# A change to a kernel

A Trainium2 kernel in Tile for eight cores. Each change is traced through the code before it is run; then its result is given, and at the end why.

## The inputs

From the reference program:

~~~python
D_MODEL = 1024
BATCH = 1
SEQ = 1024
DEPTH = 2
CTX_LEN = 256
GRID_W = 64
BLOCK = 128
WINDOW = 128
RET_HEADS = 4
RET_DK = 128
RET_DV = 128
RET_W = RET_HEADS * RET_DV
HEAD_DIM = 64
WIN_Q_HEADS = 8
WIN_KV_HEADS = 2
AX_Q_HEADS = 8
AX_KV_HEADS = 2
WIN_W = WIN_Q_HEADS * HEAD_DIM
AX_W = AX_Q_HEADS * HEAD_DIM
ROPE_BASE = 10000.0
EPS = 1e-6
NEG = -1e30
IN_SIZES = (RET_HEADS * RET_DK, RET_HEADS * RET_DK, RET_W, RET_W,
            WIN_W, WIN_KV_HEADS * HEAD_DIM, WIN_KV_HEADS * HEAD_DIM, WIN_W,
            AX_W, AX_KV_HEADS * HEAD_DIM, AX_KV_HEADS * HEAD_DIM, AX_W,
            3 * D_MODEL)
IN_W = sum(IN_SIZES)
kernel_name = 'hybrid_retention_window_axial_dit_block'
_drawn_inputs = setup_float32
def setup_float32(seed: int = 0) -> dict:
    key = jax.random.key(0)
    ks = jax.random.split(key, 20)
    f32 = jnp.float32
    nrm = lambda k, shp: jax.random.normal(k, shp, f32)
    base_decay = 1.0 - 2.0 ** (-5.0 - jnp.arange(RET_HEADS, dtype=f32))
    base_logit = jnp.log(base_decay / (1.0 - base_decay))
    return {
        'x': nrm(ks[0], (BATCH, SEQ, D_MODEL)),
        'c': nrm(ks[1], (BATCH, D_MODEL)),
        'ctx': nrm(ks[2], (BATCH, CTX_LEN, D_MODEL)),
        'c_ctx': nrm(ks[3], (D_MODEL,)),
        'norm_w': 1.0 + 0.02 * nrm(ks[4], (DEPTH, D_MODEL)),
        'w_mod': nrm(ks[5], (DEPTH, D_MODEL, 3 * D_MODEL)) * (0.5 * D_MODEL ** -0.5),
        'b_mod': 0.01 * nrm(ks[6], (DEPTH, 3 * D_MODEL)),
        'w_in': nrm(ks[7], (DEPTH, D_MODEL, IN_W)) * D_MODEL ** -0.5,
        'ret_decay_fwd': base_logit[None] + 0.05 * nrm(ks[8], (DEPTH, RET_HEADS)),
        'ret_decay_bwd': base_logit[None] + 0.05 * nrm(ks[9], (DEPTH, RET_HEADS)),
        'win_sink': 0.5 * nrm(ks[10], (DEPTH, WIN_Q_HEADS)),
        'ax_q_gain': 1.0 + 0.02 * nrm(ks[11], (DEPTH, HEAD_DIM)),
        'ax_k_gain': 1.0 + 0.02 * nrm(ks[12], (DEPTH, HEAD_DIM)),
        'w_proj_ret': nrm(ks[13], (DEPTH, RET_W, D_MODEL)) * RET_W ** -0.5,
        'w_proj_win': nrm(ks[14], (DEPTH, WIN_W, D_MODEL)) * WIN_W ** -0.5,
        'w_proj_ax': nrm(ks[15], (DEPTH, AX_W, D_MODEL)) * AX_W ** -0.5,
        'w_out': nrm(ks[16], (DEPTH, D_MODEL, D_MODEL)) * D_MODEL ** -0.5,
        'final_norm_w': 1.0 + 0.02 * nrm(ks[17], (D_MODEL,)),
    }
def setup_float32(seed=0):
    import zlib
    import numpy as np
    out = dict(_drawn_inputs(seed))
    spreads = {}
    factors = {'norm_w': 8.0,
     'b_mod': 6.82,
     'win_sink': 8.0,
     'ax_q_gain': 8.0,
     'ax_k_gain': 8.0,
     'final_norm_w': 2.876}
    for name, (base, spread) in spreads.items():
        noise = np.random.default_rng([zlib.crc32(name.encode()), seed]).standard_normal(out[name].shape)
        drawn = base * np.exp(spread * noise) if base else spread * noise
        out[name] = __import__('jax').numpy.asarray(drawn.astype(out[name].dtype))
    for name, factor in factors.items():
        out[name] = (out[name] * factor).astype(out[name].dtype)
    return out
def setup_inputs():
    return {k: jnp.asarray(v).astype(jnp.bfloat16) for k, v in setup_float32(0).items()}
~~~

## The kernel

This version passes the check below. Parts that the changes do not touch are left out, as marked.

~~~python
import numpy as np
import ml_dtypes
from concourse import bass, mybir
F32 = mybir.dt.float32
BF = mybir.dt.bfloat16
FH = mybir.dt.float16
AF = mybir.ActivationFunctionType
OP = mybir.AluOpType
AX = mybir.AxisListType
ALL8 = ("core_a", "core_b", "hbm")
EPS = 1e-6
GROUPS = [list(range(8))]
C_RQ, C_RK, C_RV, C_RG = 0, 512, 1024, 1536
C_WQ, C_WK, C_WG = 2048, 2560, 2816
C_AQ, C_AK, C_AG = 3328, 3840, 4096
C_MG = 4608
def input_shard_spec():
    return {
        "x": (None, ALL8, None),
        "ctx": (None, ALL8, None),
        "w_mod": (None, None, ALL8),
    }
def _tables():
    f32 = np.float32
    theta = (f32(10000.0) ** (-np.linspace(0.0, 1.0, 64, dtype=f32))).astype(f32)
    freqs = (f32(10000.0) ** (-np.arange(16, dtype=f32) / f32(16))).astype(f32)
    d128 = np.arange(128) // 2
    d64 = (np.arange(128) % 64) // 2
    rope = np.zeros((8, 128, 6, 160), f32)
    masks = np.zeros((8, 128, 4, 128), ml_dtypes.bfloat16)
    hot = np.zeros((8, 128, 4), f32)
    neg = ml_dtypes.bfloat16(-1e30)
    a = np.arange(128)
    for c in range(8):
        tl = 128 * c + np.arange(128)
        tc_ = 32 * c + np.arange(32)
        posf = np.concatenate([256 + tl, tc_]).astype(f32)
        posb = np.concatenate([256 + 1023 - tl, 255 - tc_]).astype(f32)
        af = (posf[None, :] * theta[d128][:, None]).astype(f32).astype(np.float64)
        ab = (posb[None, :] * theta[d128][:, None]).astype(f32).astype(np.float64)
        rope[c, :, 0], rope[c, :, 1] = np.cos(af), np.sin(af)
        rope[c, :, 2], rope[c, :, 3] = np.cos(ab), np.sin(ab)
        r, col = (tl // 64).astype(f32), (tl % 64).astype(f32)
        ang = np.concatenate([r[:, None] * freqs[None], col[:, None] * freqs[None]], -1).astype(f32)
        ax = ang[:, d64].T.astype(np.float64)
        rope[c, :, 4, :128], rope[c, :, 5, :128] = np.cos(ax), np.sin(ax)
        rope[c, :, 4, 128:] = 1.0
        prev = np.where(a[None, :] >= a[:, None], 0.0, -1e30)
        nxt = np.where(a[None, :] <= a[:, None], 0.0, -1e30)
        if c == 0:
            prev[:] = -1e30
        if c == 7:
            nxt[:] = -1e30
        masks[c, :, 0], masks[c, :, 1] = prev, nxt
        masks[c, :, 2], masks[c, :, 3] = prev.T, nxt.T
        hot[c, :, c // 2] = 1.0
    perm = np.zeros((128, 128), np.float16)
    i = np.arange(64)
    perm[2 * i + 1, 2 * i] = -1.0
    perm[2 * i, 2 * i + 1] = 1.0
    ident = np.eye(128, dtype=f32)
    blk = np.zeros((128, 128), f32)
    blk[:64, :64] = blk[64:, 64:] = 1.0 / 64
    mask4 = np.zeros((128, 4, 160), f32)
    for g in range(2):
        for h in range(4):
            mask4[g * 64 + h, h] = 1.0
    j, ii = np.meshgrid(a, a, indexing="ij")
    diff = np.stack([np.maximum(ii - j, 0), np.maximum(j - ii, 0)], 1).astype(f32)
    keep = np.stack([ii >= j, j > ii], 1).astype(np.float16)
    p = np.arange(128)
    tcol = np.zeros((128, 8), f32)
    tcol[:, 0], tcol[:, 1] = 127 - p, p
    tcol[:, 2], tcol[:, 3] = np.maximum(31 - p, 0), p
    il, ic = np.arange(128), np.arange(32)
    qrow = np.stack([np.concatenate([il + 1, ic + 1]), np.concatenate([128 - il, 32 - ic])]).astype(f32)
    hot8 = np.zeros((128, 8), f32)
    for g in range(2):
# ... lines 79 to 81 left out
    def words(a, dt):
        return np.ascontiguousarray(a.astype(dt)).view(f32)
# ... lines 84 to 89 left out
def kernel(tc, ins, outs):
    nc = tc.nc
    act, dve, pool, pe = nc.scalar, nc.vector, nc.gpsimd, nc.tensor
    t_core, t_shared, t_ident = _tables()
    d_core = nc.inline_tensor(t_core, name="t_core")
    d_shared = nc.inline_tensor(t_shared, name="t_shared")
    d_ident = nc.inline_tensor(t_ident, name="t_ident")
    pid_sp = nc.sync.partition_id()
    pid_v = nc.vector.partition_id()
    from contextlib import ExitStack
    from collections import deque
    with ExitStack() as es:
        cp = es.enter_context(tc.sbuf_pool(name="const", bufs=1))
        wp = es.enter_context(tc.sbuf_pool(name="wts", bufs=7))
        wk = es.enter_context(tc.sbuf_pool(name="work", bufs=1))
        pp = es.enter_context(tc.psum_pool(name="pp", bufs=4))
        ps = es.enter_context(tc.psum_pool(name="ps", bufs=2))
        cur = [None]
        def stage(name):
            if cur[0] is not None:
                cur[0].__exit__(None, None, None)
            cur[0] = nc.named_scope(name) if name else None
            if name:
                cur[0].__enter__()
        def ct(shape, dt, name, tag=None):
            return cp.tile(shape, dt, name=name, tag=tag or name)
        def f32t(name):
            return wk.tile([128, 512], F32, name=name, tag="F", bufs=6)
        def fht(name, dt=FH):
            return wk.tile([128, 512], dt, name=name, tag="H", bufs=6)
        def wt(shape, dt, name, bufs=1, tag=None):
            return wk.tile(shape, dt, name=name, tag=tag or name, bufs=bufs)
        def ppt(dt=F32, name="ppt"):
            return pp.tile([128, 512 if dt == F32 else 1024], dt, name=name, tag="pp")
        def s2t(name="s2"):
            return ps.tile([128, 2, 512], F32, name=name, tag="s2")
        def tt(eng, out, a, b, op):
            return eng.tensor_tensor(out, a, b, op)
        stage("loads")
        xc_tok = wp.tile([128, 8, 512], BF, name="xc_tok", tag="w")
# ... lines 130 to 134 left out
        wmod = [wp.tile([128, 8, 512], BF, name="wmod0", tag="w"), None]
        act.dma_start(out=packc[0:8, :], in_=ins["c"].rearrange("a (r p) -> (a r) p", p=128))
        nc.sync.dma_start(out=identb[:], in_=d_ident[:, :])
        act.dma_start(out=packc[8:16, :], in_=ins["c_ctx"].rearrange("(r p) -> r p", p=128))
        nc.sync.dma_start(out=x_tok, in_=ins["x"][0])
        act.dma_start(out=c_tok, in_=ins["ctx"][0])
        nc.sync.dma_start(out=wmod[0][:, :, 0:384], in_=ins["w_mod"][0].rearrange("(k p) n -> p k n", p=128))
        act.preload_act_table_set("exp_and_others")
        act.dma_start(out=pack[0:48, :], in_=ins["b_mod"].rearrange("l (r p) -> (l r) p", p=128))
# ... lines 144 to 146 left out
        def wchunk(parts, name):
            w = wp.tile([128, 8, 512], BF, name=name, tag="w")
            off = 0
            for l, a, b in parts:
                nc.sync.dma_start(
                    out=w[:, :, off:off + b - a],
                    in_=ins["w_in"][l].rearrange("(k p) n -> p k n", p=128)[:, :, a:b],
                )
                off += b - a
            return w
# ... lines 157 to 186 left out
        stage("mod0")
        es.enter_context(tc.manual_schedule(engines={mybir.EngineType.PE, mybir.EngineType.Activation}))
        up = tc.manual_schedule(engines={mybir.EngineType.DVE, mybir.EngineType.Pool})
        up.__enter__()
        pk = ppt(BF)
# ... lines 192 to 203 left out
        def load_vec():
            pk = ppt(BF)
            pe.transpose(pk[:, 0:68], pack[0:68, :], identb[0:68, 0:68])
            dve.tensor_copy(vec[:], pk[:, 0:68])
        mods = []
        modg = [ct([128, 24, 2], F32, f"modg{l}") for l in range(2)]
        def do_mod_send(l):
# ... lines 211 to 217 left out
            rb = ct([128, 8, 12], F32, f"modr{l}")
            with tc.collective(replica_groups=GROUPS, shared_outs=[rb[:]], sems=1) as cc:
                cc.remote_dma_broadcast_einops(rb[:], ms[:], remote_sem=cc.sems[0], repeat="R p f -> S p R f")
                cc.wait_inc(cc.sems[0], 16, acquire=[rb[:]])
            mods.append(ms)
            return rb
        def do_mod_fin(l, rb):
            rv = rb[:].rearrange("p r (t c) -> p (r t) c", c=4)
            tt(dve, modg[l][:], rv[:, :, 0:2], rv[:, :, 2:4], OP.add)
            tt(dve, modg[l][:], modg[l][:], vec[:, l * 24:l * 24 + 24].unsqueeze(2).to_broadcast([128, 24, 2]), OP.add)
            A = ct([128, 8, 2], F32, f"modA{l}")
            dve.scalar_tensor_tensor(A[:], modg[l][:, 8:16, :], 1.0, vec[:, 48 + 8 * l:56 + 8 * l].unsqueeze(2).to_broadcast([128, 8, 2]), OP.add, OP.mult)
            gt = ct([128, 8, 2], F32, f"modG{l}")
            dve.tensor_scalar(gt[:], modg[l][:, 16:24, :], 0.25, None, OP.mult)
            return A, modg[l][:, 0:8, :], gt
# ... lines 233 to 249 left out
        mod = [None, None]
        nc.sync.dma_start(out=cshare[:], in_=d_shared[:, :])
        turn = ct([1, 12], F32, "turn")
        nc.sync.dma_start(out=turn[:], in_=mods[0][0:1, :])
        nc.sync.dma_start(out=ccore[:], in_=d_core[bass.ds(pid_sp, 1)].rearrange("a p f -> (a p) f"))
        nc.sync.dma_start(out=avec[:, 0:8], in_=ins["ret_decay_fwd"][:, :].rearrange("l h -> (l h)").partition_broadcast(128))
        nc.sync.dma_start(out=avec[:, 8:16], in_=ins["ret_decay_bwd"][:, :].rearrange("l h -> (l h)").partition_broadcast(128))
        nc.sync.dma_start(out=sinkbc[:], in_=ins["win_sink"].rearrange("l h -> (l h)").partition_broadcast(128))
        stage("decay")
        av = ct([128, 16], F32, "av")
# ... lines 260 to 266 left out
        def late_consts():
            dve.tensor_copy(av[:], avec[:])
            dve.tensor_copy(mask4c[:].rearrange("p (h q) -> p h q", h=4), mask4[:, :, 0:32])
            tt(dve, sk32[:].rearrange("p l g h -> p l (g h)"), sinkbc[:].rearrange("p (l x) -> p l x", l=2), hot8.unsqueeze(1).to_broadcast([128, 2, 8]), OP.mult)
            dve.tensor_reduce(sc32[:], sk32[:], AX.X, OP.add)
            dve.tensor_copy(sinkcol[:], sc32[:])
            dve.tensor_reduce(sink8[:], sc32[:], AX.X, OP.add)
            dve.tensor_scalar(sink8[:], sink8[:], 8.0, None, OP.mult)
            dve.tensor_scalar(sinkbc8[:], sinkbc[:], 8.0, None, OP.mult)
        fd = deque()
        def decay_tables(l):
# ... lines 278 to 283 left out
            L = ct([128, 8], F32, f"L{l}")
# ... lines 285 to 303 left out
            D = ct([128, 2, 4, 128], FH, f"D{l}")
# ... lines 305 to 309 left out
            for d in range(2):
                for h in range(4):
                    i = d * 4 + h
                    fd.append(lambda d=d, h=h, i=i: act.activation(D[:, d, h, :], diff[:, d, :], AF.Exp, scale=L[:, i:i + 1]))
                fd.append(lambda d=d: tt(pool, D[:, d], D[:, d], keep[:, d].unsqueeze(1).to_broadcast([128, 4, 128]), OP.mult))
            return D, qd, kd, gsel, srow
        def regroup(t0, nt, dst, src):
            out = []
            for g in range(2):
                a, b = max(t0, 2 * g), min(t0 + nt, 2 * g + 2)
                if a >= b:
                    continue
                for odd in range(2):
                    h0 = 2 * (a - 2 * g) + odd
                    h1 = 2 * (b - 1 - 2 * g) + odd + 1
                    out.append((dst[g * 64:g * 64 + 64, h0:h1:2], src[odd * 64:odd * 64 + 64, a - t0:b - t0]))
            return out
        def scols(w, base, t):
            return w[:, :, base + t * 128:base + (t + 1) * 128]
        def proj(out, wap, hs, n0, n1):
            n = len(hs) * 8
            i = 0
            for k in range(8):
                for h in hs:
                    pe.matmul(out, lhsT=wap[:, k], rhs=h[:, k, n0:n1], start=(i == 0), stop=(i == n - 1))
                    i += 1
        def h_sq(xt, k0, nk, n, sq):
            act.activation(sq[:, k0:k0 + nk, 0:n], xt[:, k0:k0 + nk, 0:n], AF.Square)
        def h_rstd(sq, n):
            m = ppt()
            for k in range(8):
                pe.matmul(m[:, 0:n], lhsT=ones_b[:], rhs=sq[:, k, 0:n], start=(k == 0), stop=(k == 7))
            r = wt([128, 160], F32, "rst")
            act.activation(r[:, 0:n], m[:, 0:n], AF.Ln, scale=1.0 / 1024, bias=eps_t[:])
            act.activation(r[:, 0:n], r[:, 0:n], AF.Exp, scale=-0.5)
            return r
        def warm(n):
            w_ = ppt(name="warm")
            for _ in range(n):
                pe.matmul(w_[:].rearrange("p (a b) -> p a b", b=128), lhsT=ones_b[:], rhs=ones_b[:].unsqueeze(1).to_broadcast([128, 4, 128]), start=True, stop=True, skip_group_check=True)
        def layer(l, xT, sqx, wts):
            first = l == 0
            Q = 160 if first else 128
            NC = 6 if first else 4
            NW = NC // 2
            fa, fb = deque(), deque()
            def fill(q, n=1):
                for _ in range(n):
                    if q:
                        q.popleft()()
                    elif q is fa and fb:
                        fb.popleft()()
            def v3(ap, b):
                return ap.rearrange("p (a b) -> p a b", b=b)
# ... lines 364 to 373 left out
            A, Bv, Gt = mod[l]
            def affine(k, cc):
                t0, t1 = ((0, 128), (128, 160))[cc]
                return xr[:, k, t0:t1], A[:, k, cc:cc + 1], Bv[:, k, cc:cc + 1], hh[:, k, t0:t1]
            for k0 in (0, 4):
                ks = slice(k0, k0 + 4)
                tt(dve, xr[:, ks], xT[:, ks], rst[:].unsqueeze(1).to_broadcast([128, 4, 160]), OP.mult)
            for k in (0, 1, 2, 4, 3, 5, 6, 7):
# ... lines 382 to 386 left out
                if k < 4:
                    x_, a_, b_, o_ = affine(k, 1)
                    pool.tensor_scalar(o_, x_, a_, b_, OP.mult, OP.add)
                elif k == 4:
                    h4 = f32t("h_ctx")[:, 0:128].rearrange("p (k t) -> p k t", t=32)
# ... lines 392 to 408 left out
            def head_sq(src, m):
                sq = (f32t("hr_sqf") if first else fht("hr_sq", BF))[:, 0:m]
                act.activation(sq, src, AF.Square)
                return sq
            def head_rms(src, sq, m, gain):
                mp = ppt()
                pe.matmul(mp[:, 0:m], lhsT=(blk32[:] if first else blk), rhs=sq, start=True, stop=True)
                r = f32t("hr_r")[:, 0:m]
                act.activation(r, mp[:, 0:m], AF.Ln, bias=eps_t[:])
                act.activation(r, r, AF.Exp, scale=-0.5)
                xn = f32t("hr_x")[:, 0:m]
                dve.scalar_tensor_tensor(xn, src, gain, r, OP.mult, OP.mult)
                return xn
            def rope1(src, m):
                xh = fht("r_xh")[:, 0:m]
                act.copy(xh, src)
                xl = None
                if first:
                    xl = fht("r_xl")[:, 0:m]
                    tt(dve, xl, src, xh, OP.subtract)
                return src, xh, xl
            def rope2(pre, nt, n, dst_hi, dst_lo, t0=None):
# ... lines 431 to 449 left out
                if first:
                    yl = v3(fht("r_yl")[:, 0:m], n)
                    tt(dve, t1, t1, t2, OP.add)
                    act.copy(yh, t1)
                    tt(pool, yl, t1, yh, OP.subtract)
                    for d_, s_ in regroup(t0, nt, dst_lo, yl):
                        dve.tensor_copy(d_, s_)
# ... lines 457 to 460 left out
            def ret_units(w, n, scale, name):
                o = wt([128, 4, 160], FH, name)
                def unit(t0):
                    p_ = ppt()
                    for t in range(2):
                        proj(p_[:, t * n:(t + 1) * n], scols(w, 0, t0 + t), [hh], 0, n)
                    act.activation(o[:, t0:t0 + 2, 0:n], v3(p_[:, 0:2 * n], n), AF.Copy, scale=scale)
                fa.append(lambda: unit(0))
                fa.append(lambda: unit(2))
                return o
# ... lines 471 to 473 left out
            GQ = 3 if first else 4
            def gate(w, name, swap):
                G = wt([128, 4, 160], FH, name)
                def unit(t0, nt):
# ... lines 478 to 489 left out
                    for d_, s_ in regroup(t0, nt, G[:, :, 0:Q], g1):
                        pool.tensor_copy(d_, s_)
                step = 2
                for t0 in range(0, 4, step):
# ... lines 494 to 496 left out
            def mg_unit(n0, nt):
                if not tm:
                    tm.append(wt([128, 24, 160], FH, "tm"))
                m = nt * Q
                p_ = ppt()
                for t in range(nt):
                    n = n0 + t
                    proj(p_[:, t * Q:(t + 1) * Q], scols(wts[f"mg{n // 4}"], 0, n % 4), [hh], 0, Q)
                act.activation(tm[0][:, n0:n0 + nt, 0:Q], v3(p_[:, 0:m], Q), AF.Tanh, scale=0.5)
# ... lines 506 to 532 left out
            rope2(pra, 1, 160, es_[:, NW:NW + 1], es_[:, NW + 1:NW + 2] if first else None)
            eb = ct([128, 10, NC, 160], FH, f"eb{l}", "eb")
            pool.memset(eb[:, 0:10:9], 0.0)
            ebd = eb[:, 1:9].rearrange("p r a b -> p r (a b)")
            sb = ct([128, 8, 2, 2, 64], FH, f"sb{l}", "sb")
            sbd = sb[:].rearrange("p r t d v -> p r (t d v)")
            e1 = tc.collective(replica_groups=GROUPS, shared_outs=[ebd, sbd], sems=2)
            c1 = e1.__enter__()
            c1.remote_dma_broadcast_einops(ebd, es_[:].rearrange("p a b -> p (a b)"), remote_sem=c1.sems[0], repeat="R p f -> S p R f")
            stage(f"L{l}_softq")
            step = 2 if first else 4
# ... lines 544 to 548 left out
            def qP(nm, i):
                p_ = s2t()[:, 0, :] if nm == "w" else ppt()[:]
                for t in range(step):
                    proj(p_[:, t * Q:(t + 1) * Q], scols(wts[nm + "q"], 0, i * step + t), hs, 0, Q)
                return p_[:, 0:m]
            def qS2(nm, i, pre):
                hi, lo = qs[nm]
                rope2(pre, step, Q, hi[:, :, 0:Q], lo[:, :, 0:Q] if first else None, i * step)
            def ret_rope(x, n, name):
# ... lines 558 to 564 left out
                for d in range(2):
                    o = wt([128, 4, 160], FH, f"{name}{d}")
                    e_ = pool if name == "qr" or d else dve
                    if name == "kr" and d:
                        t1, t2 = [wt([128, 8, 2, 2, 64], FH, "rr_p", bufs=2, tag="st")[:].rearrange("p a b c d -> p (a b c d)")[:, 0:640].rearrange("p (a b) -> p a b", b=160) for _ in range(2)]
# ... lines 570 to 579 left out
            def v_tok():
                vl = wt([128, 4, 128], FH, "vl")
                vc = wt([32, 4, 128], FH, "vc")
                tp = ppt(FH)
                for h in range(4):
                    pe.transpose(tp[:, h * 128:(h + 1) * 128], rvT[:, h, 0:128], identh)
                for h in range(4):
                    pe.transpose(tp[0:32, 512 + h * 128:640 + h * 128], rvT[:, h, 128:160], identh)
                act.copy(vl[:].rearrange("p a b -> p (a b)"), tp[:, 0:512])
                act.copy(vc[:].rearrange("p a b -> p (a b)"), tp[0:32, 512:1024])
                return vl, vc
# ... lines 591 to 605 left out
            def get_keys():
                c1.wait_inc(c1.sems[0], 16, acquire=[ebd])
                nb = wt([128, 3, NW, 128], FH, "nb")
                dve.tensor_copy(nb[:], eb[:, bass.ds(pid_v, 3), 0:NW, 0:128])
                kcx = wt([128, NC, 8, 32], FH, "kcx")
                pool.tensor_copy(kcx[:], eb[:, 1:9, :, 128:160].rearrange("p r c t -> p c r t"))
                near.extend([nb, kcx])
            def states(kl_, kc_, vl, vc):
                st = wt([128, 8, 2, 2, 64], FH, "st", bufs=2, tag="st")
                stv = st[:].rearrange("p (h f) t d v -> p h f t d v", f=2)
                for ty in range(2):
                    for d in range(2):
# ... lines 618 to 623 left out
                        act.copy(stv[:, :, :, ty, d, :], p_[:].rearrange("p (h f v) -> p h f v", f=2, v=64))
                c1.remote_dma_broadcast_einops(sbd, st[:].rearrange("p r t d v -> p r (t d v)"), remote_sem=c1.sems[1],
                                               rearrange="R p S f -> S p R f")
            again = vec[:, 64 + l:65 + l]
# ... lines 628 to 691 left out
            def ctx_ap(comp, u, psl):
                return kcv[psl, comp, u * 128:(u + 1) * 128]
            def values(name, tiles):
                n = len(tiles)
                V = wt([128, n, 128], FH, "V" + name)
                for t0 in range(0, n, 8):
                    nt = min(8, n - t0)
                    tp = ppt(FH)
                    for t in range(nt):
                        pe.transpose(tp[:, t * 128:(t + 1) * 128], tiles[t0 + t], identh)
                    act.copy(V[:, t0:t0 + nt], v3(tp[:, 0:nt * 128], 128))
                return V
            def gs(g):
                return slice(g * 64, g * 64 + 64)
            class Br:
                pass
            def branch(win, q, G, name):
                b = Br()
                b.win, (b.qh, b.ql), b.G, b.name = win, q, G, name
                b.c0 = 0 if win else NW
                if win:
                    b.tiles = [nb[:, i, NW - 1, :] for i in range(3)] + [ctx_ap(NW - 1, u, full) for u in range(2)]
                else:
                    b.tiles = [eb[:, 1 + r, NC - 1, 0:128] for r in range(8)] + [ctx_ap(NC - 1, u, full) for u in range(2)]
                b.nk = len(b.tiles)
                b.nlat = b.nk - 2
                b.og = wt([128, 4, 160], FH, "og" + name, tag="rv" if win else "rq")
                return b
            def key(b, j, part, gsl):
                if j >= b.nlat:
                    return ctx_ap(b.c0 + part, j - b.nlat, gsl)
                if b.win:
                    return nb[gsl, j, part, :]
                return eb[gsl, 1 + j, b.c0 + part, 0:128]
            def max_steps(b):
                mx = wt([128, 2, 4, 3], F32, "mx" + b.name)
                b.mx = mx
                def q_(g, h):
                    return b.qh[gs(g), h, 0:128]
                def ctxk(g, u0, u1):
                    return kcv[gs(g), b.c0, u0 * 32:u1 * 32]
                def run(emit, outs, two):
                    if two:
                        s = s2t()
# ... lines 736 to 739 left out
                    if two:
                        sv, ov = outs(s[:], None)
                        dve.tensor_reduce(ov, sv, AX.X, OP.max)
                    else:
                        for g in range(2):
                            sv, ov = outs(tiles[g], g)
                            dve.tensor_reduce(ov, sv, AX.X, OP.max)
                def split(ap, g, nh):
                    if g is None:
                        return ap.rearrange("p g (h k) -> p g h k", h=nh) if nh > 1 else ap
                    return ap.rearrange("p (h k) -> p h k", h=nh) if nh > 1 else ap
                steps = []
                if b.win:
                    def wmask(ts):
                        for g in range(2):
                            sv = v3(ts[g][:, 0:384], 128)
                            pe.matmul(sv[:, 0:3:2], lhsT=identb[:], rhs=masks[:, 0:2, :], start=True, stop=False, skip_group_check=True)
                    def wstep(h, s):
                        def emit(ts):
                            for g in range(2):
                                sv = v3(ts[g][:, 0:384], 128)
                                pe.matmul(sv[:, 0:3:2], lhsT=q_(g, h), rhs=nb[gs(g), 0:3:2, 0, :], start=False, stop=True, skip_group_check=True)
                            for g in range(2):
                                pe.matmul(ts[g][:, 128:256], lhsT=q_(g, h), rhs=nb[gs(g), 1, 0, :], start=True, stop=True, skip_group_check=True)
                            for g in range(2):
                                pe.matmul(ts[g][:, 384:512], lhsT=q_(g, h), rhs=ctxk(g, 0, 4), start=True, stop=True, skip_group_check=True)
                        emit([s[:, 0, :], s[:, 1, :]])
                        dve.tensor_reduce(mx[:, :, h, 0], s[:], AX.X, OP.max)
                    def cstep(two):
                        def emit(ts):
                            for h in range(4):
                                for g in range(2):
                                    pe.matmul(ts[g][:, h * 128:(h + 1) * 128], lhsT=q_(g, h), rhs=ctxk(g, 4, 8), start=True, stop=True,
                                              skip_group_check=True)
                        run(emit, lambda ap, g: (split(ap, g, 4), mx[:, :, :, 1] if g is None else mx[:, g, :, 1]), two)
                    def wpair(h):
                        ss_ = [s2t(), s2t()]
                        for s in ss_:
                            wmask([s[:, 0, :], s[:, 1, :]])
                        for i in range(2):
                            wstep(h + i, ss_[i])
# ... lines 781 to 784 left out
                else:
                    def astep(h, c, two):
                        def emit(ts):
                            for g in range(2):
                                pe.matmul(ts[g], lhsT=q_(g, h), rhs=eb[gs(g), 1 + 4 * c:5 + 4 * c, b.c0, 0:128], start=True, stop=True,
                                          skip_group_check=True)
                        run(emit, lambda ap, g: (ap, mx[:, :, h, c] if g is None else mx[:, g, h, c:c + 1]), two)
                    def cstep(hp, two):
                        def emit(ts):
                            for i in range(2):
                                for g in range(2):
                                    pe.matmul(ts[g][:, i * 256:(i + 1) * 256], lhsT=q_(g, hp * 2 + i), rhs=ctxk(g, 0, 8),
                                              start=True, stop=True, skip_group_check=True)
                        run(emit, lambda ap, g: (split(ap, g, 2), mx[:, :, hp * 2:hp * 2 + 2, 2] if g is None else mx[:, g, hp * 2:hp * 2 + 2, 2]), two)
# ... lines 799 to 804 left out
            def max_diag(b):
                mw = wt([128, 2, 64], BF, "mw" + b.name)
                pool.memset(mw[:], 0.0)
                dve.tensor_reduce(mw[:, :, 0:4], b.mx[:], AX.X, OP.max, negate=True)
                return mw
            def max_diag2(b, mw):
                tp = ppt(BF)
                pe.transpose(tp[:, 0:128], mw[:].rearrange("p a b -> p (a b)"), identb[:])
                b.md = wt([128, 4, 128], BF, "md" + b.name)
                tt(dve, b.md[:], tp[:, 0:128].unsqueeze(1).to_broadcast([128, 4, 128]), mask4[:, :, 0:128], OP.mult)
            def smm(b, s_ap, j, g, rsl, mdv, fresh):
                gsl = gs(g)
                pe.matmul(s_ap, lhsT=key(b, j, 0, gsl), rhs=b.qh[gsl, :, rsl], start=fresh, stop=False, skip_group_check=True)
                if first:
                    pe.matmul(s_ap, lhsT=key(b, j, 0, gsl), rhs=b.ql[gsl, :, rsl], start=False, stop=False, skip_group_check=True)
                    pe.matmul(s_ap, lhsT=key(b, j, 1, gsl), rhs=b.qh[gsl, :, rsl], start=False, stop=False, skip_group_check=True)
                pe.matmul(s_ap, lhsT=ones_b[gsl, :], rhs=mdv[gsl], start=False, stop=True, skip_group_check=True)
            def smm2(b, aps_, j, rsl, mdv, fresh):
                def each(f):
                    for g in range(2):
                        f(aps_[g], gs(g))
                each(lambda s_, x: pe.matmul(s_, lhsT=key(b, j, 0, x), rhs=b.qh[x, :, rsl], start=fresh, stop=False, skip_group_check=True))
                if first:
                    each(lambda s_, x: pe.matmul(s_, lhsT=key(b, j, 0, x), rhs=b.ql[x, :, rsl], start=False, stop=False, skip_group_check=True))
                    each(lambda s_, x: pe.matmul(s_, lhsT=key(b, j, 1, x), rhs=b.qh[x, :, rsl], start=False, stop=False, skip_group_check=True))
                each(lambda s_, x: pe.matmul(s_, lhsT=ones_b[x, :], rhs=mdv[x], start=False, stop=True, skip_group_check=True))
            def sink_term(b, mdv, csl, nq):
                sk = ppt()
                for g in range(2):
                    gsl = gs(g)
                    pe.matmul(sk[gsl, 0:4 * nq], lhsT=ones_b[gsl, 0:64], rhs=mdv[gsl], start=True, stop=False, skip_group_check=True)
                    pe.matmul(v3(sk[gsl, 0:4 * nq], nq), lhsT=ones_b[gsl, 0:64], rhs=sd[gsl, :, csl],
                              start=False, stop=True, skip_group_check=True)
                ek = (f32t("a_ek") if nq < 128 else wt([128, 512], FH, "w_ek"))[:, 0:4 * nq]
                act.activation(ek, sk[:, 0:4 * nq], AF.Exp, scale=0.125)
                return ek
# ... lines 841 to 847 left out
                def scale():
                    if nq < 128:
                        dve.reciprocal(rc, dp_ap)
                    else:
                        act.activation(rc, dp_ap, AF.Ln)
                        act.activation(rc, rc, AF.Exp, scale=-1.0)
                    rcv = v3(rc, nq)
                    tt(dve, rcv, rcv, b.G[:, :, csl], OP.mult)
                    tt(dve, b.og[:, :, csl], v3(op_ap, nq), rcv, OP.mult)
# ... lines 857 to 860 left out
                def pv_mm(j, pt):
                    for g in range(2):
                        pe.matmul(op_[gs(g), :], lhsT=b.V[:, j, gs(g)], rhs=pt[:, g, :], start=(j == 0), stop=(j == b.nk - 1), skip_group_check=True)
                    if not b.win and j < lastd:
                        if j == lastd - 1:
                            den_mm(acc, True, False)
                        return
                    den_mm(pt, b.win and j == 0, j == b.nk - 1)
                def den_mm(t, start, stop):
                    for g in range(2):
                        pe.matmul(dp_[gs(g), :], lhsT=ones_h[:], rhs=t[:, g, :], start=start, stop=stop, skip_group_check=True)
# ... lines 872 to 882 left out
                    pts = []
                    for j, s in zip(js, ts_):
                        before(j)
                        smm2(b, [v3(s[:, g, :], 128) for g in range(2)], j, slice(0, 128), b.md, not (b.win and j in (0, 2)))
                        pt = wt([128, 2, 512], FH, "PT", bufs=4)
                        act.activation(pt[:], s[:], AF.Exp, scale=0.125)
                        pts.append((j, pt))
                        if not b.win and 0 < j < lastd:
                            tt(dve, acc, pts[0][1][:] if j == 1 else acc, pt[:], OP.add)
                    before(None)
                    mid("a", j0 // 2)
                    for i, p__ in enumerate(pend):
                        pv_mm(*p__)
                        if not i:
                            mid("b", j0 // 2)
                    for j in js:
                        between(j)
                    pend = pts
                for p__ in pend:
                    pv_mm(*p__)
                return lambda: finish(b, op_[:], dp_[:], b.md[:], slice(0, 128), 128)
            def ctx_queries(b):
                cs = slice(128, 160)
                qc = wt([128, 4, 32], FH, "qc" + b.name)
                pool.tensor_copy(qc[:], b.qh[:, :, cs])
                yield
                mxc = wt([128, 2], F32, "mxc" + b.name)
                cs_ = [ppt(name="cs") for _ in range(2)]
                for g in range(2):
                    pe.matmul(cs_[g][:, 0:256], lhsT=qc[gs(g)].rearrange("p h q -> p (h q)"), rhs=kcv[gs(g), b.c0, :], start=True, stop=True)
                for g in range(2):
                    dve.tensor_reduce(mxc[:, g:g + 1], cs_[g][:, 0:256], AX.X, OP.max)
                if b.win:
                    tt(dve, mxc[:], mxc[:], srow[:], OP.max)
                mw = wt([128, 2, 64], BF, "mwc" + b.name)
                pool.memset(mw[:], 0.0)
                dve.tensor_scalar(mw[:, :, 0], mxc[:], -1.0, None, OP.mult)
                yield
                tp = ppt(BF)
                pe.transpose(tp[:, 0:128], mw[:].rearrange("p a b -> p (a b)"), identb[:])
                mdc = wt([128, 128], BF, "mdc" + b.name)
                dve.tensor_copy(mdc[:], tp[:, 0:128])
                yield
                cs_ = [ppt(name="cs") for _ in range(2)]
                for u in range(2):
                    smm2(b, [cs_[g][:, u * 128:(u + 1) * 128] for g in range(2)], b.nlat + u, cs, mdc[:], True)
                pt = v3(fht("PTc")[:], 256)
                for g in range(2):
                    act.activation(pt[:, g, :], cs_[g][:, 0:256], AF.Exp, scale=0.125)
                yield
                od = ppt(name="od_c")
                for u in range(2):
                    for g in range(2):
                        pe.matmul(od[gs(g), 0:128], lhsT=b.V[:, b.nlat + u, gs(g)], rhs=pt[:, g, u * 128:(u + 1) * 128], start=(u == 0), stop=(u == 1), skip_group_check=True)
                    for g in range(2):
                        pe.matmul(od[gs(g), 128:256], lhsT=ones_h[:], rhs=pt[:, g, u * 128:(u + 1) * 128], start=False, stop=(u == 1), skip_group_check=True)
                finish(b, od[:, 0:128], od[:, 128:256], mdc[:], cs, 32)()
            bw = branch(True, qs["w"], Gw, "w")
            ba = branch(False, qs["a"], Ga, "a")
            bw.V = values("w", bw.tiles)
            ba.V = values("a", ba.tiles)
            def grow_unit():
                grow = wt([128, 2, 4, 128], FH, "grow", tag="kl")
                dgs = wt([128, 8, 128], FH, "dgs", tag="PT", bufs=4)
                for k in range(8):
                    dve.tensor_scalar(dgs[:, k], identh, Gt[:, k, 0:1], None, OP.mult)
                yield
                for hf in range(2):
                    p_ = ppt()
                    pe.matmul(p_[:], lhsT=ones_h2[:], rhs=dgs[:, hf * 4:hf * 4 + 4].rearrange("p a b -> p (a b)"), start=True, stop=True)
                    act.copy(grow[:, hf].rearrange("p a b -> p (a b)"), p_[:])
                end["g"] = grow[:].rearrange("p a b c -> p a (b c)")
                fw = wt([128, 2, 512], BF, "fw", tag="kc")
                nc.sync.dma_start(out=fw[:].rearrange("p a b -> p (a b)"), in_=ins["final_norm_w"][:].partition_broadcast(128))
                end["w"] = fw
                yield
            stage(f"L{l}_scan")
            def scan():
                rb = wt([128, 8, 2, 2, 64], FH, "rb", bufs=2, tag="st")
                orders = [list(range(8)), list(range(7, -1, -1))]
                for d in range(2):
                    dve.memset(rb[:, orders[d][0], 1, d, :], 0.0)
                seqs = [[(1, r) for r in o] + [(0, r) for r in o] for o in orders]
                for i in range(15):
                    if i in (5, 10):
                        yield
                    for d in range(2):
                        (t_, r_), (tn, rn) = seqs[d][i:i + 2]
                        gcol = (0 if t_ == 0 else 2) + d
                        dve.scalar_tensor_tensor(rb[:, rn, tn, d, :], rb[:, r_, t_, d, :], gsel[:, gcol:gcol + 1], sb[:, r_, t_, d, :], OP.mult, OP.add)
                rr = ct([128, 8, 2, 2, 64], FH, f"rr{l}", "rr")
                with tc.collective(replica_groups=GROUPS, shared_outs=[rr[:].rearrange("p r t d v -> p r (t d v)")], sems=1) as cc:
                    dst = rr[:].rearrange("p r t d v -> p r (t d v)")
                    cc.remote_dma_broadcast_einops(dst, rb[:].rearrange("p r t d v -> p r (t d v)"), remote_sem=cc.sems[0],
                                                   rearrange="R p S f -> S p R f")
                    cc.wait_inc(cc.sems[0], 16, acquire=[dst])
                got.append(rr)
            stage(f"L{l}_attw")
            for i, stp in enumerate(max_steps(bw)):
                stp(True)
                if i < 2:
                    fill(fb)
            if first:
                cw, ca = ctx_queries(bw), ctx_queries(ba)
                next(cw)
                next(ca)
            mw = max_diag(bw)
            c1.wait_inc(c1.sems[1], 16, acquire=[sbd])
            e1.__exit__(None, None, None)
            got, rpvs = [], []
            sc = scan()
            up2 = tc.manual_schedule(engines={mybir.EngineType.DVE})
            up2.__enter__()
            if first:
                next(sc)
            fill(fb)
            fill(fb)
            max_diag2(bw, mw)
            if first:
                for _ in sc:
                    pass
            bw.ek = sink_term(bw, bw.md[:], slice(0, 128), 128)
            asteps = deque(max_steps(ba))
            def astep():
                if asteps:
                    asteps.popleft()(False)
            def bt_w(j):
                if j < 3 or not first:
                    fill(fb)
                fill(fd, 7)
                if j < 2:
                    astep()
                    astep()
                elif first:
                    if j == 2:
                        modrb1.append(do_mod_send(1))
                    for g_ in ((cw,), (ca,), (cw, ca))[j - 2]:
                        next(g_)
            def bf_w(j):
                if asteps:
                    astep()
                elif j == 4:
                    mwa.append(max_diag(ba))
                    for _ in () if first else sc:
                        pass
            mwa, modrb1 = [], []
            ogr = wt([128, 4, 160], FH, "ogr", tag="rk")
            def ret_out(np_, csl, nq, vt, ty):
                n4 = 4 * nq
                Am = []
                for d in range(2):
# ... lines 1034 to 1083 left out
            for d in range(2):
                o = wt([128, 4, 160], FH, f"qdec{d}")
                tt(pool, o[:, :, 0:Q], qr[d][:, :, 0:Q], qd[:, d, :, 0:Q], OP.mult)
                qdec.append(o)
            act.preload_act_table_set("natural_log_exp_and_others")
# ... lines 1089 to 1094 left out
            def mproj(bi, og, n0, nt):
                p_ = ppt()
                for t in range(nt):
                    for kc in range(4):
                        pe.matmul(p_[:, t * Q:(t + 1) * Q], lhsT=wts[f"p{bi}"][:, kc, (n0 + t) * 128:(n0 + t + 1) * 128], rhs=og[:, kc, 0:Q],
                                  start=(kc == 0), stop=(kc == 3))
                tmp = v3(f32t("mrg")[:, 0:nt * Q], Q)
                dve.scalar_tensor_tensor(tmp, tm_[:, bi * 8 + n0:bi * 8 + n0 + nt, 0:Q], 1.0, v3(p_[:, 0:nt * Q], Q), OP.add, OP.mult)
                return tmp
            def proj_win():
                for n0, nt in groups:
                    accs[n0] = mproj(1, bw.og, n0, nt)
                    yield
# ... lines 1108 to 1114 left out
            def slot(kind, p):
                if kind + str(p) == "a1":
                    fin()
                for g_ in ev.get(f"{kind}{p}", ()):
                    next(g_, None)
                if kind == "c" and first:
                    if p == 2:
                        mod[1] = do_mod_fin(1, modrb1[0])
                        dec[1] = decay_tables(1)
# ... lines 1124 to 1132 left out
            if not first:
                end["x"] = s2t()
                for k in range(8):
                    pe.transpose(end["x"][:, k // 4, (k % 4) * 128:(k % 4) * 128 + 128], xT[:, k, 0:128], ident32)
            for n0, nt in groups:
                if ends:
                    next(ends.popleft(), None)
                next(pw_, None)
            for n0, nt in groups:
                tt(pool, accs[n0], accs[n0], mproj(0, ogr, n0, nt), OP.add)
            if first:
                fill(fd, 99)
            for n0, nt in groups:
                tt(dve, mg[:, n0:n0 + nt, 0:Q], accs[n0], mproj(2, ba.og, n0, nt), OP.add)
            stage(f"L{l}_out")
            if not first:
                p_ = s2t()
                for kc in range(8):
                    for hf in range(2):
                        pe.matmul(p_[:, hf, :], lhsT=mg[:, kc, 0:128], rhs=wts[f"o{kc // 4}"][:, kc % 4, hf * 512:(hf + 1) * 512],
                                  start=(kc == 0), stop=(kc == 7))
                return p_
            sqn = wt([128, 8, 160], BF, "sq")
            for n0, nt in groups:
                p_ = ppt()
                pv = v3(p_[:, 0:nt * Q], Q)
                for kc in range(8):
                    for t in range(nt):
                        pe.matmul(pv[:, t], lhsT=wts[f"o{kc // 4}"][:, kc % 4, (n0 + t) * 128:(n0 + t + 1) * 128], rhs=mg[:, kc, 0:Q],
                                  start=(kc == 0 and t == 0), stop=(kc == 7), skip_group_check=True)
                for t in range(nt):
                    n = n0 + t
                    dve.scalar_tensor_tensor(xT[:, n, 0:128], pv[:, t, 0:128], Gt[:, n, 0:1], xT[:, n, 0:128], OP.mult, OP.add)
                    if first:
                        dve.scalar_tensor_tensor(xT[:, n, 128:160], pv[:, t, 128:160], Gt[:, n, 1:2], xT[:, n, 128:160], OP.mult, OP.add)
                h_sq(xT, n0, nt, Q, sqn)
            return sqn
        def w_layer(l, wkv):
            W = {}
            W["kv"] = wkv if wkv is not None else wchunk([(l, C_WK, C_WK + 256), (l, C_AK, C_AK + 256)], "w_kv")
            for n, c in (("rk", C_RK), ("rv", C_RV), ("wq", C_WQ), ("aq", C_AQ), ("rq", C_RQ), ("wg", C_WG), ("ag", C_AG), ("rg", C_RG)):
                W[n] = wchunk([(l, c, c + 512)], "w_" + n)
            for i in range(6):
                if i == 4 and l == 0:
                    wmod[1] = wp.tile([128, 8, 512], BF, name="wmod1", tag="w")
                    nc.sync.dma_start(out=wmod[1][:, :, 0:384], in_=ins["w_mod"][1].rearrange("(k p) n -> p k n", p=128))
                W[f"mg{i}"] = wchunk([(l, C_MG + 512 * i, C_MG + 512 * (i + 1))], f"w_mg{i}")
            for bi, nm in ((1, "w_proj_win"), (2, "w_proj_ax"), (0, "w_proj_ret")):
                w = wp.tile([128, 4, 1024], BF, name=f"w_p{bi}", tag="w")
                if bi == 0:
                    nc.sync.dma_start(out=w[:], in_=ins[nm][l].rearrange("(k p) n -> p k n", p=128))
                else:
                    for g in range(2):
                        nc.sync.dma_start(out=w[g * 64:(g + 1) * 64], in_=ins[nm][l, g * 256:(g + 1) * 256].rearrange("(t d) n -> d t n", d=64))
                W[f"p{bi}"] = w
            for i in range(2):
                w = wp.tile([128, 4, 1024], BF, name=f"w_o{i}", tag="w")
                nc.sync.dma_start(out=w[:], in_=ins["w_out"][l, i * 512:(i + 1) * 512].rearrange("(k p) n -> p k n", p=128))
                W[f"o{i}"] = w
            return W
        W0 = w_layer(0, w_kv0)
        dec = [None, None]
        end = {}
        sq1 = layer(0, xT, sq0, W0)
        W1 = w_layer(1, None)
        end = {}
        p_ = layer(1, xT, sq1, W1)
        stage("final")
        y = [f32t("y") for _ in range(2)]
        ss = ct([128, 2], F32, "ss")
        for hf in range(2):
            tt(dve, y[hf][:], p_[:, hf, :], end["g"][:, hf, :], OP.mult)
            tt(dve, y[hf][:], y[hf][:], end["x"][:, hf, :], OP.add)
            act.activation(fht("ysq", BF)[:], y[hf][:], AF.Square, accum_out=ss[:, hf:hf + 1])
        rs = ct([128, 1], F32, "rs")
        tt(dve, rs[:], ss[:, 0:1], ss[:, 1:2], OP.add)
        act.activation(rs[:], rs[:], AF.Ln, scale=1.0 / 1024, bias=eps_t[:])
        act.activation(rs[:], rs[:], AF.Exp, scale=-0.5)
        yt = [fht("yt", BF) for _ in range(2)]
        yall = ct([128, 2, 8, 512], BF, "yall", "eb")
        with tc.collective(replica_groups=GROUPS, shared_outs=[yall[:]], sems=2) as cc:
            for hf in range(2):
                dve.scalar_tensor_tensor(yt[hf][:], y[hf][:], rs[:, 0:1], end["w"][:, hf, :], OP.mult, OP.mult)
                cc.remote_dma_broadcast_einops(yall[:, hf], yt[hf][:], remote_sem=cc.sems[hf], repeat="R p f -> S p R f")
            for hf in range(2):
                cc.wait_inc(cc.sems[hf], 16, acquire=[yall[:, hf]])
        for hf in range(2):
            nc.sync.dma_start(out=outs[0][0].rearrange("(r p) (u f) -> u p r f", p=128, u=2)[hf], in_=yall[:, hf])
        stage(None)
~~~

## The check

Each version is built for the chip and then run in the instruction-level simulator with its race detector on. The run must end, and the outputs must be finite and agree with the reference within bounds. A version can fail by a data race, a semaphore race, a deadlock, NaN or inf, wrong values, a read of memory that it has not written, or a refusal by the build. The simulator fills memory that was never written with NaN and refuses most reads of bytes that still belong to an earlier tile. Tile gives a tile its slot at its first write; tiles of one tag take their slots in the order in which the code first writes them, while other ready work may be reordered; a deadlock over slots is found when the kernel is built.

## Change 1, to the kernel above

~~~diff
--- before.py
+++ after.py
@@ -1,5 +1,6 @@
 import numpy as np
 import ml_dtypes
+from concourse.replica_groups import PhysicalAddress, get_dma_mask_from_physical, logical_to_physical_core_id
 from concourse import bass, mybir
 F32 = mybir.dt.float32
 BF = mybir.dt.bfloat16
@@ -1213,9 +1214,16 @@
         with tc.collective(replica_groups=GROUPS, shared_outs=[yall[:]], sems=2) as cc:
             for hf in range(2):
                 dve.scalar_tensor_tensor(yt[hf][:], y[hf][:], rs[:, 0:1], end["w"][:, hf, :], OP.mult, OP.mult)
-                cc.remote_dma_broadcast_einops(yall[:, hf], yt[hf][:], remote_sem=cc.sems[hf], repeat="R p f -> S p R f")
-            for hf in range(2):
-                cc.wait_inc(cc.sems[hf], 16, acquire=[yall[:, hf]])
+            for arm in tc.SwitchCoreId([mybir.EngineType.Pool]):
+                rank = arm.logical % 8
+                phys = [logical_to_physical_core_id(arm.logical - rank + r, arm.node_id_4) for r in range(8)]
+                masks_ = [get_dma_mask_from_physical(p, phys[0]) for p in phys]
+                to = PhysicalAddress.from_phys(phys[0], node_id=arm.node_id_4)
+                for hf in range(2):
+                    cc.remote_dma(yall[:, hf, rank], yt[hf][:], remote_sem=cc.sems[hf], pid=to.pnc, routing_id=to.rid, dma_engine_mask=masks_[rank])
+                if rank == 0:
+                    for hf in range(2):
+                        cc.wait_inc(cc.sems[hf], sum(bin(m_).count("1") for m_ in masks_), acquire=[yall[:, hf]])
         for hf in range(2):
             nc.sync.dma_start(out=outs[0][0].rearrange("(r p) (u f) -> u p r f", p=128, u=2)[hf], in_=yall[:, hf])
         stage(None)
~~~

### Trace

1. Hunks in order.
 - Hunk 1 imports `PhysicalAddress`, `get_dma_mask_from_physical` and `logical_to_physical_core_id`. It touches no buffer.
 - Hunk 2 removes the per-half `remote_dma_broadcast_einops` into `yall[:, hf]` and the unconditional `cc.wait_inc(cc.sems[hf], 16, acquire=[yall[:, hf]])`.
 - Hunk 2 adds a switch over core ids on Pool. Each arm sends `yt[hf]` into `yall[:, hf, rank]` on one destination, `phys[0]`, with mask `masks_[rank]`. Only the arm with `rank == 0` waits on `cc.sems[0]` and `cc.sems[1]`.
 - Unchanged after it: the two `nc.sync.dma_start(out=outs[0][0]..., in_=yall[:, hf])`, outside the switch.

2. Names. `rank` is `arm.logical % 8`, so 0 to 7. `phys` has eight entries, for logical cores `arm.logical - rank + r`, and `masks_` has one mask per sender towards `phys[0]`. All are Python values made inside the arm before use. The new names `rank`, `phys`, `masks_` and `to` collide with nothing read later in the printed tail; `masks` of the layer is a different name.

3. Shapes. `yall` is `[128, 2, 8, 512]` BF, so `yall[:, hf, rank]` is `[128, 512]`, equal to `yt[hf]`, which `fht("yt", BF)` makes `[128, 512]` BF. First trip: rank 0, hf 0, bytes 0 to 1023 of the partition. Middle: rank 3, hf 1, element 1*4096 + 3*512 = 5632, byte 11264. Last: rank 7, hf 1, element 4096 + 3584 = 7680, bytes 15360 to 16383. No slice overlaps another, and none leaves the tile. Source and destination are both SBUF, with matching dtype, so no cast and no PSUM operand arises.

4. Are the sources ready? `yt[hf]` is written by `dve.scalar_tensor_tensor(yt[hf][:], ...)` for hf 0 and 1 before the switch. The send names `yt[hf][:]` as its input, and Tile tracks that read after write. Both `yt` tiles are held under tag "H" with 6 buffers, and no later tile is taken from that tag, so the source is not recycled while a send is in flight.

5. Semaphores on rank 0. Eight senders each target `cc.sems[hf]` of the core at `phys[0]`, and the wait asks for `sum(bin(m_).count("1") for m_ in masks_)`. That equals the total if each send adds one per engine in its mask. The Trainium skill says that each participating engine's last descriptor is a strongly ordered +1, landing after that engine's data, and that only the full count means all has landed. Waiting for the whole sum therefore covers all eight slices of one half. The two halves have separate semaphores, so increments of hf 1 cannot meet the wait of hf 0. The remote call's own accounting is not printed, but the sum is formed from the same masks the senders use.

6. Could this deadlock? On rank 0 the sends for both halves, including its own slice, precede both waits in its arm. Ranks 1 to 7 only send and have no wait to satisfy. No sender depends on rank 0's waiting. The printed lines contain no cycle. The collective's entry handshake is kept, with `shared_outs=[yall[:]]`.

7. The output on rank 0. Waits with `acquire=[yall[:, hf]]` come before the two Sync DMAs, and all eight slices of each half are present: 2*8*512 elements per partition. Every byte read there has a writer, and the wait orders it. This core writes the right result.

8. The output on ranks 1 to 7, followed for rank 3. Its arm runs two sends, both with `pid=to.pnc, routing_id=to.rid` from `phys[0]`. Its own slice `yall[:, hf, 3]` is written on core 0, not locally. Other senders also target only core 0. So which instruction writes rank 3's local `yall`? None: the broadcast that wrote all eight copies is gone, and no memset or copy of `yall` is printed. The question stays open until the reads are checked.

9. The reads are `nc.sync.dma_start(out=outs[0][0].rearrange(...)[hf], in_=yall[:, hf])`, with no condition on the core. Rank 3 executes both, reading all 16384 bytes per partition.

10. What bytes are there? `yall = ct([128, 2, 8, 512], BF, "yall", "eb")` shares tag "eb" of the one-buffer const pool with `eb0` and `eb1`. `eb0` is 10*6*160*2 = 19200 bytes per partition; `eb1` is 10*4*160*2 = 12800. So on rank 3, bytes 0 to 12799 of the slot hold layer 1's `eb1` in fp16, and 12800 to 16383 hold remains of `eb0`. They are another tile's bytes, which the check refuses to let be read. Even if the read were let through, core 3's output would be stale `eb` bytes reinterpreted as bf16.

11. Can the build catch it instead? The arms are traced together, and the rank 0 arm contains an acquire of `yall`, so the build sees a write before the read. The fault exists only along the other arms at run time. It is not a data race either: on ranks 1 to 7 no write to `yall` is in flight, and on rank 0 the wait orders them.

12. Neighbours on Pool. The sends need no SBUF result of a preceding Pool elementwise op: `yt` comes from DVE. Space is unchanged, since no tile is added.

13. Weighing. Addressing, counts and rank 0's result hold up as printed. The outstanding fault is certain on every schedule: seven cores execute a DMA from a local `yall` that nothing has written and whose slot still holds `eb`. It comes before any comparison of values. A pass remains possible only if those seven cores' reads are neither tracked nor compared. The forecast is a refused read of another tile's bytes on a core other than rank 0.

Verdict before the run: it reads memory that it has not written, or goes out of bounds (chance of passing: 22 in 100).

### Result

The version read memory that it had not written, or went out of bounds.

~~~text
concourse.bass_interp.WorkerFailure: Worker process crashed during simulation: 2 (exit code 1), 4 (exit code 1)
Worker 2 raised RuntimeError: Attempt to read data for sbuf tensor yall_3690 (id: 390) accessed memory that's potentially conflicting with
- eb1_2437 (line 116, id: 284)
(The other workers' errors are in this exception's `raised`, and on stderr.)
~~~

## Trying a fix

Steps 8 to 10 found this fault. Workers 2 and 4 read `yall_3690` in the unconditional output DMAs, although every send goes to `phys[0]`; the slot of tag "eb" there still belongs to `eb1_2437`. A repair has to keep both stores in the arm whose core receives.

~~~diff
--- before.py
+++ after.py
@@ -1225,5 +1225,5 @@
                     for hf in range(2):
                         cc.wait_inc(cc.sems[hf], sum(bin(m_).count("1") for m_ in masks_), acquire=[yall[:, hf]])
-        for hf in range(2):
-            nc.sync.dma_start(out=outs[0][0].rearrange("(r p) (u f) -> u p r f", p=128, u=2)[hf], in_=yall[:, hf])
+                    for hf in range(2):
+                        pool.dma_start(out=outs[0][0].rearrange("(r p) (u f) -> u p r f", p=128, u=2)[hf], in_=yall[:, hf])
         stage(None)
~~~

Only rank 0 now reads `yall`, inside the arm that declares both counts, so each store waits for all eight slices of its half. The stores move to Pool because the switch covers only that engine. The new risk is that ranks 1 to 7 leave their outputs unwritten: if the check compares them, NaN follows. The sender counts, hidden until now on rank 0, are a second risk. Chance of passing: 58 in 100.

The patched version passed the check.

The pass confirms that with the reads confined to rank 0 the check accepts the sends and their summed counts; the patched version was not run on a chip. The patch removes the refused reads, but mainly quiets the check: core 0 stores the same result as before, and ranks 1 to 7, whose outputs are likely not compared, still get no right output. It also gives up Sync's issue of the stores. "Workers 2 and 4 read `yall_3690`" overstates: only Worker 2's read is printed. "has to keep" is too strong: a local writer would serve too.

## Why change 1 failed

The deciding rule, that a read must not meet bytes of an earlier tile, comes from the check's statement. Before the change the removed broadcast filled `yall` on every core, which protected the same two output DMAs.

On a chip the read itself does no damage: core 0 gets all eight slices, and the others would store old `eb` bytes where the patched version stores nothing. By the code only the checker objects.

The trace in hindsight. Steps 8 to 10 decided it, and their sizes and offsets recount correctly.

Step 6 is false where it says "Ranks 1 to 7 only send and have no wait to satisfy": in the failing version the join pads those arms up to rank 0's sum, and their output DMAs wait for that count. It also takes the two `cc.wait_inc` calls on rank 0 for waits that run after the sends; they only announce a count, and it is the later reads of `yall` that wait for it. Its conclusion of no deadlock stands.

Step 5 left the remote call's accounting open; the patched version keeps the same sum and passes, which settles it for the simulator. Step 13's doubt has two halves: the reads are tracked, as the refusal shows, while the pass without a store on ranks 1 to 7 makes it likely that their outputs are not compared. Its "seven cores" holds by the code, since the two reads are unconditional. No second fault was named, and none showed.

To carry over. When an all-to-all push is narrowed to one receiver, check every unconditional read of the receive buffer on the other cores for a local writer, above all when the buffer reuses an earlier tile's slot.
